# A change to a kernel

A Trainium2 kernel in Tile for eight cores. Each change is traced through the code before it is run; then its result is given, and at the end why.

## The inputs

From the reference program:

~~~python
D_MODEL = 1024
BATCH = 1
SEQ = 512
DEPTH = 1
CHUNK = 128
SGU_HEADS = 8
SGU_HEAD_DIM = D_MODEL // SGU_HEADS
SGU_WIDTH = SGU_HEADS * SGU_HEAD_DIM
POOL_WINDOWS = (2, 4, 8, 16)
POOL_GROUPS = len(POOL_WINDOWS)
POOL_WIDTH = D_MODEL
POOL_GROUP_DIM = POOL_WIDTH // POOL_GROUPS
N_BRANCHES = 2
SPLIT_SGU = 2 * SGU_WIDTH
SPLIT_POOL = SPLIT_SGU + POOL_WIDTH
IN_WIDTH = SPLIT_POOL + N_BRANCHES * D_MODEL
N_EXPERTS = 16
N_EXPERT_GROUPS = 4
EXPERTS_PER_GROUP = N_EXPERTS // N_EXPERT_GROUPS
TOP_K = 2
D_EXPERT = D_MODEL // 2
N_MOD = 6
EPS = 1e-6
kernel_name = 'hybrid_sgu_pool_grouped_moe_adaln'
_drawn_inputs = setup_float32
def setup_float32(seed: int = 0) -> dict:
    key = jax.random.key(0)
    ks = jax.random.split(key, 24)
    f32 = jnp.float32
    nrm = lambda k, shape, s: jax.random.normal(k, shape, f32) * s
    L, D = DEPTH, D_MODEL
    return {
        'x': nrm(ks[0], (BATCH, SEQ, D), 1.0),
        'c': nrm(ks[1], (BATCH, D), 1.0),
        'w_ada': nrm(ks[2], (L, D, N_MOD * D), 0.5 * D ** -0.5),
        'b_ada': nrm(ks[3], (L, N_MOD * D), 0.02),
        'norm_mix_g': 1.0 + nrm(ks[4], (L, D), 0.02),
        'w_in': nrm(ks[5], (L, D, IN_WIDTH), D ** -0.5),
        'v_norm_g': 1.0 + nrm(ks[6], (L, SGU_WIDTH), 0.02),
        'sgu_w': nrm(ks[7], (L, SGU_HEADS, CHUNK, CHUNK), CHUNK ** -0.5),
        'sgu_b': 1.0 + nrm(ks[8], (L, SGU_HEADS, CHUNK), 0.1),
        'pool_w': nrm(ks[9], (L, POOL_GROUPS, POOL_GROUP_DIM, POOL_GROUP_DIM), POOL_GROUP_DIM ** -0.5),
        'pool_scale': 1.0 + nrm(ks[10], (L, POOL_WIDTH), 0.1),
        'w_branch_a': nrm(ks[11], (L, SGU_WIDTH, D), SGU_WIDTH ** -0.5),
        'w_branch_b': nrm(ks[12], (L, POOL_WIDTH, D), POOL_WIDTH ** -0.5),
        'w_out': nrm(ks[13], (L, D, D), D ** -0.5),
        'norm_ffn_g': 1.0 + nrm(ks[14], (L, D), 0.02),
        'router_w': nrm(ks[15], (D, N_EXPERTS), D ** -0.5),
        'router_bias': nrm(ks[16], (N_EXPERTS,), 0.01),
        'w_exp_gate': nrm(ks[17], (L, N_EXPERTS, D, D_EXPERT), D ** -0.5),
        'w_exp_up': nrm(ks[18], (L, N_EXPERTS, D, D_EXPERT), D ** -0.5),
        'w_exp_down': nrm(ks[19], (L, N_EXPERTS, D_EXPERT, D), D_EXPERT ** -0.5),
        'final_norm_g': 1.0 + nrm(ks[20], (D,), 0.02),
    }
def setup_float32(seed=0):
    import zlib
    import numpy as np
    out = dict(_drawn_inputs(seed))
    spreads = {}
    factors = {'norm_mix_g': 6.159,
     'v_norm_g': 17.753,
     'final_norm_g': 8.116,
     'norm_ffn_g': 8.0,
     'router_bias': 4.248}
    for name, (base, spread) in spreads.items():
        noise = np.random.default_rng([zlib.crc32(name.encode()), seed]).standard_normal(out[name].shape)
        drawn = base * np.exp(spread * noise) if base else spread * noise
        out[name] = jnp.asarray(drawn.astype(out[name].dtype))
    for name, factor in factors.items():
        out[name] = (out[name] * factor).astype(out[name].dtype)
    return out
def setup_inputs():
    return {k: jnp.asarray(v).astype(jnp.bfloat16) for k, v in setup_float32(0).items()}
~~~

## The kernel

This version passes the check below. Parts that the changes do not touch are left out, as marked.

~~~python
import numpy as np
import ml_dtypes
from contextlib import ExitStack
import concourse.bass as bass
from concourse import mybir
AF = mybir.ActivationFunctionType
OP = mybir.AluOpType
AX = mybir.AxisListType
BF = mybir.dt.bfloat16
F32 = mybir.dt.float32
F16 = mybir.dt.float16
GROUP = [list(range(8))]
EPS = 1e-6
SYNC = mybir.DependencyInfo(mybir.DependencyClass.Sync, mybir.DependencyReason.DATA)
ALL = ("core_a", "core_b", "hbm")
QUAD = ("core_a", "core_b")
C = 160
NS = 4 * C
def input_shard_spec():
    return {
        "c": (None, ALL),
        "w_ada": (None, ALL, None),
        "norm_ffn_g": (None, ALL),
        "v_norm_g": (None, ALL),
        "sgu_w": (None, ALL, None, None),
        "sgu_b": (None, ALL, None),
        "pool_w": (None, QUAD, None, "hbm"),
        "pool_scale": (None, ALL),
        "w_branch_a": (None, None, ALL),
        "w_branch_b": (None, None, ALL),
        "w_out": (None, None, ALL),
        "router_w": (ALL, None),
        "w_exp_gate": (None, QUAD, None, "hbm"),
        "w_exp_up": (None, QUAD, None, "hbm"),
        "w_exp_down": (None, QUAD, "hbm", None),
        "final_norm_g": (ALL,),
    }
def _const_tables():
    bf = ml_dtypes.bfloat16
    i = np.arange(128)
    ident = np.eye(128, dtype=np.float32)
    causal_t = (i[:, None] <= i[None, :]).astype(np.float32)
    before = (i[:, None] < i[None, :]).astype(np.float32)
    ones = np.ones((128, 128), np.float32)
    mats = np.concatenate([ident, causal_t, before, ones], axis=1).astype(bf)
    band = np.zeros((4, 128, 4, 128), np.float32)
    for g, w in enumerate((2, 4, 8, 16)):
        d = i[None, :] - i[:, None]
        inside = ((d >= 0) & (d < w)).astype(np.float32)
        first = inside / np.minimum(i + 1, w)[None, :].astype(np.float32) - ident
        hi = first.astype(bf).astype(np.float32)
        band[g, :, 0] = hi
        band[g, :, 1] = first - hi
        band[g, :, 2] = inside / w - ident
        dp = d + 128
        band[g, :, 3] = ((dp >= 0) & (dp < w)).astype(np.float32) / w
    band = band.reshape(4 * 128, 512).astype(bf)
    slot_id = (512 * np.arange(4)[:, None] + np.arange(C)[None, :] + 1).reshape(-1)
    iota = np.broadcast_to(slot_id, (128, NS)).astype(np.float16)
    base = np.broadcast_to(np.tile(512 * np.arange(4) + 1, 4) / 128.0, (128, 16)).astype(np.float16)
    tie = np.where(np.arange(4)[:, None] <= np.arange(4)[None, :], -1e-30, 0.0).reshape(-1)
    low = (np.arange(4)[None, :] < np.arange(4)[:, None]).astype(np.float32).reshape(-1)
    small = np.concatenate([tie, low]).astype(np.float32)
    small = np.concatenate([np.broadcast_to(small, (128, small.size)), slot_id.reshape(5, 128).T], axis=1)
    parts = (mats, iota, base, small.astype(np.float32))
    bits = [np.ascontiguousarray(a).view(np.uint16) for a in parts]
    return np.ascontiguousarray(np.concatenate(bits, axis=1)).view(bf), band
def kernel(tc, ins, outs):
    nc = tc.nc
    V, S, T, G = nc.vector, nc.scalar, nc.tensor, nc.gpsimd
    out = outs[0]
    tab_np, band_np = _const_tables()
    tab_d = nc.inline_tensor(tab_np, name="tab_c")
    band_d = nc.inline_tensor(band_np, name="band_c")
    es = ExitStack()
    sb = es.enter_context(tc.sbuf_pool(name="sb", bufs=1))
    wk = es.enter_context(tc.sbuf_pool(name="wk", bufs=2))
    pm = es.enter_context(tc.psum_pool(name="pm", bufs=8))
    def bank(shape=(128, 512), name="mm", dtype=F32):
        return pm.tile(list(shape), dtype, name=name, tag="mm")
    def after(dma, *insts):
        for i in insts:
            tc.add_manual_dep(dma.ins, i.ins.name, SYNC, reason="load order")
        return dma
    S.preload_act_table(AF.Gelu_apprx_tanh)
    cT = sb.tile([128, 1], BF, name="cT")
    nc.sync.dma_start(cT[:], ins["c"][0, :].rearrange("(p o) -> p o", o=1))
    wada = sb.tile([128, 6144], BF, name="wada", tag="wada")
    for m in range(2):
        nc.sync.dma_start(wada[:, m * 1024 : (m + 1) * 1024], ins["w_ada"][0, :, m * 1024 : (m + 1) * 1024])
    TW = 512 + NS + 16 + 74
    tab = sb.tile([128, TW], BF, name="tab")
    nc.sync.dma_start(tab[:, 0:128], tab_d[:, 0:128])
    ident, causal_t, before, ones = (tab[:, k * 128 : (k + 1) * 128] for k in range(4))
    iota = tab[:, 512 : 512 + NS].bitcast(F16)
    c_base = tab[:, 512 + NS : 528 + NS].bitcast(F16)
    small = tab[:, 528 + NS : TW].bitcast(F32)
    c_tie, c_low, c_pi = small[:, 0:16], small[:, 16:32], small[:, 32:37]
    x = sb.tile([128, 4, 1024], BF, name="x", tag="big0")
    def load_x(ch):
        return nc.sync.dma_start(x[:, ch, :], ins["x"][0, ch * 128 : (ch + 1) * 128, :])
    load_x(0)
    load_x(1)
    bmix = sb.tile([128, 2, 8], BF, name="bmix")
    nc.sync.dma_start(bmix[:], ins["b_ada"][0, 0:2048].rearrange("(m p j) -> p m j", m=2, j=8))
    gmix = sb.tile([128, 8], BF, name="gmix")
    nc.sync.dma_start(gmix[:], ins["norm_mix_g"][0, :].rearrange("(p j) -> p j", j=8))
    load_x(2)
    pid = nc.sync.partition_id()
    grp = pid // 2
    tpid = T.partition_id()
    tgrp = tpid // 2
    win_v = ins["w_in"][0, :, :].rearrange("(p j) e -> p j e", j=8)
    def win_tile(name, n):
        return sb.tile([128, 8, n], BF, name=name, tag=name)
    w_v, w_p, w_u, w_ga, w_gb = (
        win_tile(nm, n) for nm, n in (("w_v", 128), ("w_p", 128), ("w_u", 128), ("w_ga", 128), ("w_gb", 128))
    )
    hh8 = sb.tile([128, 8, 512], BF, name="hh8", tag="hh8")
    hl8 = sb.tile([128, 8, 512], F16, name="hl8", tag="hl8")
    hh = [hh8[:, j, :] for j in range(8)]
    hl = [hl8[:, j, :] for j in range(8)]
    band = sb.tile([128, 4, 128], BF, name="band")
    wpool = sb.tile([128, 2, 128], BF, name="wpool")
    rows2 = sb.tile([2, 128], BF, name="rows2")
    rows5 = sb.tile([5, 128], BF, name="rows5")
    sguw = sb.tile([128, 128], BF, name="sguw")
    sgub = sb.tile([128, 128], BF, name="sgub")
    wb, wa, wo = (sb.tile([128, 8, 128], BF, name=nm) for nm in ("wb", "wa", "wo"))
    rw = sb.tile([128, 16], BF, name="rw")
    rbias = sb.tile([128, 16], BF, name="rbias")
    fgrow = sb.tile([128, 128], BF, name="fgrow")
    paced = []
    def load(dst, src, *deps):
        paced.append(after(nc.sync.dma_start(dst, src), *deps, *paced[-3:-2]))
    def load_win(t, col, *deps):
        load(t[:], win_v[:, :, bass.ds(col, t.shape[2])], *deps)
    def load_kp(t, name):
        load(t[:], ins[name][0, :, :].rearrange("(p j) e -> p j e", j=8))
    wgu, wd = {}, {}
    def load_gate_up(e, *deps, tag=None):
        if tag:
            t = sb.tile([128, 2, 8, 256], BF, name=f"wgu{e}", tag=tag)
        else:
            t = r_p[:].rearrange("p r f -> p (r f)")[:, e * 4096 : (e + 1) * 4096]
            t = t.rearrange("p (i j f) -> p i j f", i=2, j=8)
        for i, nm in enumerate(("w_exp_gate", "w_exp_up")):
            load(t[:, i], ins[nm][0, e, :, :].rearrange("(p j) f -> p j f", j=8), *deps)
        wgu[e] = t
    def load_down(es_, tag):
        t = sb.tile([128, len(es_), 2, 1024], BF, name=f"wd{es_[0]}", tag=tag)
        for n, e in enumerate(es_):
            load(t[:, n], ins["w_exp_down"][0, e, :, :].rearrange("(a p) d -> p a d", p=128))
            wd[e] = t[:, n]
    def loads_1(dep):
        load_win(w_v, pid * 128 + 1024, dep)
        load_win(w_p, pid * 128 + 2048)
        load_win(w_u, pid * 128)
        load(tab[:, 128:], tab_d[:, 128:])
        nc.sync.dma_start(sguw[:], ins["sgu_w"][0, 0, :, :])
        nc.sync.dma_start(sgub[:], ins["sgu_b"][0, 0, :].partition_broadcast(128))
        nc.sync.dma_start(rows2[0:1, :], ins["v_norm_g"][:, :])
        nc.sync.dma_start(rows2[1:2, :], ins["pool_scale"][:, :])
        load(wada[:, 2048:4096], ins["w_ada"][0, :, 2048:4096])
        load(wada[:, 4096:6144], ins["w_ada"][0, :, 4096:6144])
        load(band[:], band_d[bass.ds(grp * 128, 128), :].rearrange("p (k q) -> p k q", k=4))
        nc.sync.dma_start(wpool[:], ins["pool_w"][0, 0, :, :].rearrange("(j p) e -> p j e", p=128))
        load_win(w_ga, pid * 128 + 3072)
        load_win(w_gb, pid * 128 + 4096)
        nc.sync.dma_start(rows5[0:1, :], ins["norm_ffn_g"][:, :])
        nc.sync.dma_start(
            rows5[1:5, :], ins["b_ada"][0, 2048:6144].rearrange("(m q) -> m q", m=4)[:, bass.ds(pid * 128, 128)]
        )
        load_kp(wa, "w_branch_a")
        load_kp(wb, "w_branch_b")
        load_kp(wo, "w_out")
        nc.sync.dma_start(rw[:], ins["router_w"][:, :])
        nc.sync.dma_start(rbias[:], ins["router_bias"][:].partition_broadcast(128))
        nc.sync.dma_start(fgrow[:], ins["final_norm_g"][:].partition_broadcast(128))
    r_mod = sb.tile([128, 8, 16], F32, name="r_mod")
    r_m2 = sb.tile([128, 8, 4], F32, name="r_m2")
    r_st = sb.tile([128, 8, 24], F32, name="r_st")
    r_ya = sb.tile([128, 8, 1024], BF, name="r_ya")
    r_yb = [sb.tile([128, 8, 512], BF, name=f"r_yb{i}") for i in range(2)]
    r_p = sb.tile([128, 8, 1024], BF, name="r_p")
    r_mg = [sb.tile([128, 8, 256], BF, name=f"r_mg{i}") for i in range(4)]
    r_sl = sb.tile([128, 8, 16], F32, name="r_sl")
    r_rt = sb.tile([128, 8, 68], F32, name="r_rt")
    r_x = sb.tile([128, 8, C], BF, name="r_x")
    r_y = sb.tile([128, 8, C], BF, name="r_y")
    r_o = [sb.tile([128, 8, 128], BF, name=f"r_o{i}") for i in range(4)]
    r_ss = sb.tile([128, 8, 4], F32, name="r_ss")
    shared = [r_mod, r_m2, r_st, r_ya, *r_yb, r_p, *r_mg, r_sl, r_rt, r_x, r_y, *r_o, r_ss]
    dests = [r_mod, r_m2, r_st, r_ya, *r_yb, r_p, *r_mg, r_sl, r_rt, r_x, r_y, *r_o, r_ss]
    class Exchange:
        def __init__(self, cc, tiles):
            self.cc, self.sem = cc, {id(t): s for t, s in zip(tiles, cc.sems)}
        def run(self, dst, src, **pattern):
            sem = self.sem[id(dst)]
            flat = dst[:].rearrange("p r f -> p (r f)") if "sizes" in pattern else dst[:]
            inc = self.cc.remote_dma_broadcast_einops(flat, src, remote_sem=sem, **pattern)
            self.cc.wait_inc(sem, inc, acquire=[dst[:]])
        def gather(self, dst, src):
            self.run(dst, src, repeat="R p f -> S p R f")
        def gather_pj(self, dst, src):
            self.run(dst, src, repeat="R (q j) f -> S (R q) (j f)", sizes={"j": 8})
        def alltoall(self, dst, src):
            self.run(dst, src, rearrange="R p (S d) -> S p R d")
        def alltoall_pj(self, dst, src):
            self.run(dst, src, rearrange="R (q j) (S f) -> S (R q) (j f)", sizes={"j": 8, "S": 8})
    main = es.enter_context(
        tc.collective(replica_groups=GROUP, shared_outs=[t[:] for t in shared], sems=len(dests))
    )
    ex = Exchange(main, dests)
    mhalf = sb.tile([128, 4], F32, name="mhalf")
    G.memset(mhalf[:], -0.5)
    ones32 = sb.tile([128, 128], F32, name="ones32")
    G.memset(ones32[:], 1.0)
    eps1 = sb.tile([128, 1], F32, name="eps1")
    G.memset(eps1[:], EPS)
    def rsqrt(dst, src, n):
        G.tensor_tensor(dst, src, mhalf[:, 0:n], OP.pow)
    def rsqrt_mean(dst, ssq, name):
        l = sb.tile([128, 4], F32, name=name)
        S.activation(l[:], ssq, AF.Ln, scale=1.0 / 1024, bias=eps1[:])
        S.activation(dst, l[:], AF.Exp, scale=-0.5)
    def lo16(ap):
        return ap.bitcast(F16)
    E = mybir.EngineType
    es.enter_context(tc.manual_schedule(engines={E.PE, E.Activation, E.DVE, E.Pool, E.SP}))
    wz = sb.tile([128, 640], BF, name="wz")
    V.memset(wz[:], 0.0)
    cth = sb.tile([128, 1], F32, name="cth")
    S.activation(cth[:], cT[:], AF.Tanh, scale=0.5)
    cact = sb.tile([128, 1], F32, name="cact")
    V.scalar_tensor_tensor(cact[:], cth[:], 1.0, cT[:], OP.add, OP.mult)
    cact2 = sb.tile([128, 2], F16, name="cact2")
    V.tensor_scalar(cact2[:, 0:1], cact[:], 0.5, None, OP.mult)
    V.scalar_tensor_tensor(cact2[:, 1:2], cact[:], 0.5, cact2[:, 0:1], OP.mult, OP.subtract)
    def warm(n, *deps):
        ps = bank(name="warm") if n else None
        for i in range(n):
            mm = T.matmul(ps[:], wz[:, 0:128], wz[:, 128:640], start=True, stop=True)
            if i == 0:
                after(mm, *deps)
    ssx = sb.tile([128, 4], F32, name="ssx")
    junk = sb.tile([128, 1024], BF, name="junk", tag="f2")
    junk2 = sb.tile([128, 1024], BF, name="junk2", tag="ug")
    for ch in (0, 2):
# ... lines 250 to 252 left out
    for m in range(2):
        w = wada[:, m * 1024 : (m + 1) * 1024].rearrange("p (q j) -> p j q", j=8)
        for j in range(8):
            mm = T.matmul(ps_md[:, m * 8 + j, :], w[:, j, :], cact2[:], start=True, stop=True)
        if m == 0:
            after(load_x(3), mm)
    mods = sb.tile([128, 16], F32, name="mods")
    got_mods = V.tensor_reduce(mods[:], ps_md[:], axis=AX.X, op=OP.add)
    ex.gather(r_mod, mods[:])
    loads_1(got_mods)
    V.scalar_tensor_tensor(junk2[:], x[:, 1, :], 1.0, x[:, 1, :], OP.mult, OP.mult, accum_out=ssx[:, 1:2])
    xps = [bank((128, 2, 512), f"xps{i}", BF) for i in range(4)]
    for ch in range(4):
        warm((2, 0, 0, 0)[ch])
        for j in range(8):
            T.transpose(
                xps[j // 2][:, j % 2, ch * 128 : (ch + 1) * 128],
                x[:, ch, :].rearrange("t (p j) -> t j p", j=8)[:, j, :], ident,
            )
    mod1 = sb.tile([128, 16], F32, name="mod1")
    V.tensor_reduce(mod1[:], r_mod[:].rearrange("p r f -> p f r"), axis=AX.X, op=OP.add)
    V.tensor_tensor(mod1[:], mod1[:], bmix[:].rearrange("p m j -> p (m j)"), OP.add)
    amix = sb.tile([128, 8], F32, name="amix")
    V.scalar_tensor_tensor(amix[:], mod1[:, 8:16], 1.0, gmix[:], OP.add, OP.mult)
    sh2 = sb.tile([128, 8, 2], F16, name="sh2")
# ... lines 278 to 280 left out
    msx = sb.tile([128, 4], F32, name="msx")
    rstdx = sb.tile([128, 4], F32, name="rstdx")
    rx = sb.tile([128, 2, 4], F32, name="rx")
    dgh = sb.tile([128, 4, 128], BF, name="dgh")
    dgl = sb.tile([128, 4, 128], F16, name="dgl")
    ps_v = bank(name="ps_v")
    vb = sb.tile([128, 128], F32, name="vb")
    ps_vb = bank((128, 128), "ps_vb")
    for k in range(8):
        for i in range(2):
            T.matmul(
                ps_vb[:], sh2[:, k, i : i + 1].to_broadcast([128, 128]), w_v[:, k, :],
                start=(k == 0 and i == 0), stop=(k == 7 and i == 1),
            )
    late = 4
    hk = sb.tile([128, 512], F32, name="hk", tag="f0")
    for n, k in enumerate((0, 2, late, 6, 1, 3, 5, 7)):
        ps = xps[k // 2][:, k % 2, :]
        if k == late:
            S.activation(hk[:], ps, AF.Copy, scale=amix[:, k : k + 1])
            continue
        S.activation(hh[k], ps, AF.Copy, scale=amix[:, k : k + 1])
# ... lines 303 to 321 left out
    rxh = sb.tile([128, 4], BF, name="rxh")
# ... lines 323 to 328 left out
    def shift_col(n, w):
        for k in range(8):
            T.matmul(ps_sc[:, n, :], w[:, k, :], sh2[:, k, :], start=(k == 0), stop=(k == 7))
    shift_col(0, w_u)
    vpre = sb.tile([128, 4, 128], F32, name="vpre", tag="f0")
    vg = sb.tile([128, 4, 128], F32, name="vg", tag="vg")
    st = sb.tile([128, 24], F32, name="st")
    for ch in range(4):
# ... lines 337 to 341 left out
    for ch in range(4):
        got_st = V.bn_stats(st[:, ch * 6 : ch * 6 + 6], vg[:, ch, :])
    ex.gather(r_st, st[:])
    pTh = sb.tile([128, 4, 128], BF, name="pTh")
    pTl = sb.tile([128, 4, 128], F16, name="pTl")
    for ch in range(4):
        ps = bank((128, 128))
# ... lines 349 to 356 left out
    def chan_major(w, ps=None, ks=range(8)):
        ps = ps or bank()
        for k in ks:
            for i, h in enumerate((hh, hl)):
                T.matmul(ps[:], w[:, k, :], h[k], start=(k == 0 and i == 0), stop=(k == 7 and i == 1))
        return ps
# ... lines 363 to 365 left out
    rrow = sb.tile([128, 512], F32, name="rrow", tag="rrow")
    S.activation(rrow[:], ps_rr[:], AF.Copy)
    ps_q = bank()
    for ch in range(4):
# ... lines 370 to 382 left out
    wsT = sb.tile([128, 128], BF, name="wsT")
    scol = sb.tile([128, 3], F32, name="scol")
    V.tensor_reduce(scol[:, 0:1], ps_sc[:, 0, :], axis=AX.X, op=OP.add)
    mv = sb.tile([128, 4, 2], F32, name="mv")
    for ch in range(4):
        V.bn_aggr(mv[:, ch, :], r_st[:, :, ch * 6 : ch * 6 + 6])
    vv = sb.tile([128, 4], F32, name="vv")
    V.tensor_scalar(vv[:], mv[:, :, 1], EPS, None, OP.add)
    rstdv = sb.tile([128, 4], F32, name="rstdv")
    rsqrt(rstdv[:], vv[:], 4)
    pq = sb.tile([128, 1024], BF, name="pq", tag="qh")
# ... lines 394 to 396 left out
    vn = sb.tile([128, 4, 128], F32, name="vn", tag="f0")
    vnh = sb.tile([128, 4, 128], BF, name="vnh")
    vnl = sb.tile([128, 4, 128], F16, name="vnl")
    for ch in range(4):
# ... lines 401 to 404 left out
    cols2 = sb.tile([128, 2], F32, name="cols2")
    V.tensor_copy(cols2[:], prow2[:])
    vng, psc = cols2[:, 0:1], cols2[:, 1:2]
    upre = sb.tile([128, 512], F32, name="upre", tag="f1")
    V.tensor_tensor(upre[:], ps_u[:], rrow[:], OP.mult)
    ug = sb.tile([128, 512], F32, name="ug", tag="ug")
    S.activation(ug[:], upre[:], AF.Gelu_apprx_tanh, bias=scol[:, 0:1])
    ps_s = bank()
    for ch in range(4):
# ... lines 414 to 416 left out
    sg = sb.tile([128, 512], F32, name="sg", tag="f2")
# ... lines 418 to 421 left out
    ya = sb.tile([128, 1024], BF, name="ya", tag="ya")
# ... lines 423 to 440 left out
    mods2 = sb.tile([128, 32], F32, name="mods2")
# ... lines 442 to 445 left out
    cols5 = sb.tile([128, 5], F32, name="cols5")
# ... lines 447 to 449 left out
    for ch in range(4):
        T.transpose(ps_x[:, ch * 128 : (ch + 1) * 128], x[:, ch, bass.ds(tpid * 128, 128)], ident)
    xT = sb.tile([128, 512], BF, name="xT")
    S.activation(xT[:], ps_x[:], AF.Copy)
    chan_major(w_ga, ps_ga, range(2, 4))
    for hf in range(2):
        ps = bank((128, 256))
# ... lines 457 to 463 left out
        yb = sb.tile([128, 512], BF, name=f"yb{hf}")
# ... lines 465 to 467 left out
    def gate(n, ps):
        pre = sb.tile([128, 512], F32, name=f"gpre{n}", tag=f"f{n}")
        V.tensor_tensor(pre[:], ps[:], rrow[:], OP.mult)
        t = sb.tile([128, 512], F32, name=f"gate{n}")
        S.activation(t[:], pre[:], AF.Tanh, scale=0.5, bias=scol[:, n + 1 : n + 2])
        return t
# ... lines 474 to 476 left out
    mod = sb.tile([128, 4], F32, name="mod")
    V.tensor_reduce(mod[:], r_m2[:].rearrange("p r f -> p f r"), axis=AX.X, op=OP.add)
    V.tensor_tensor(mod[:], mod[:], bown, OP.add)
    shf, gf = mod[:, 1:2], mod[:, 3:4]
    gmh = sb.tile([128, 1], F32, name="gmh")
    V.tensor_scalar(gmh[:], mod[:, 0:1], 0.5, None, OP.mult)
    gp = sb.tile([128, 1], F32, name="gp")
    V.scalar_tensor_tensor(gp[:], mod[:, 2:3], 1.0, gffn, OP.add, OP.mult)
    ident32 = sb.tile([128, 128], F32, name="ident32")
    G.tensor_copy(ident32[:], ident)
    rwg = sb.tile([128, 16], F32, name="rwg")
    rw32 = sb.tile([128, 16], F32, name="rw32")
    V.tensor_copy(rw32[:], rw[:])
    V.tensor_scalar(rwg[:], rw[:], gp[:], None, OP.mult)
    shb = sb.tile([128, 128], F32, name="shb")
    V.tensor_scalar(shb[:], ones, shf, None, OP.mult)
    gfd = sb.tile([128, 128], BF, name="gfd")
# ... lines 494 to 501 left out
    m2 = sb.tile([128, 512], F32, name="m2", tag="f2")
    V.scalar_tensor_tensor(m2[:], ta[:], 1.0, ps_a[:], OP.add, OP.mult)
    for qt in range(4):
# ... lines 505 to 510 left out
        m1 = sb.tile([128, 128], F32, name=f"m1_{qt}")
        V.scalar_tensor_tensor(m1[:], tb[:, c], 1.0, ps_b[:], OP.add, OP.mult)
        V.tensor_tensor(m1[:], m1[:], m2[:, c], OP.add)
        mg = sb.tile([128, 256], BF, name=f"mg{qt}")
# ... lines 515 to 519 left out
    slp = sb.tile([128, 16], F32, name="slp")
# ... lines 521 to 523 left out
    shl = sb.tile([128, 16], F32, name="shl")
    warm(4)
    x1 = sb.tile([128, 512], F32, name="x1", tag="vg")
    rt = sb.tile([128, 4, 17], F32, name="rt")
    sq = sb.tile([128, 128], F32, name="sq")
    ps_lg = bank((128, 4, 16), "ps_lg")
    ps_x2 = [bank((128, 128), f"ps_x2{i}") for i in range(4)]
    def out_proj(qt):
        c = slice(qt * 128, (qt + 1) * 128)
        ps_o = bank((128, 128))
        for k in range(8):
            for i in range(2):
                r = r_mg[qt][:, k, i * 128 : (i + 1) * 128]
                T.matmul(ps_o[:], wo[:, k, :], lo16(r) if i else r, start=(k == 0 and i == 0), stop=(k == 7 and i == 1))
        V.scalar_tensor_tensor(x1[:, c], ps_o[:], gmh[:], xT[:, c], OP.mult, OP.add)
    def partials(qt):
        xq = x1[:, qt * 128 : (qt + 1) * 128]
        T.matmul(ps_lg[:, qt, :], xq, rwg[:], start=(qt == 0), stop=True, skip_group_check=True)
        T.matmul(ps_x2[qt][:], xq, ident32[:], start=True, stop=True)
        S.activation(sq[:], ps_x2[qt][:], AF.Square, accum_out=rt[:, qt, 16:17])
    out_proj(0)
    for qt in range(1, 4):
# ... lines 546 to 548 left out
    got_rt = V.tensor_copy(rt[:, :, 0:16], ps_lg[:])
    ex.gather(r_rt, rt[:].rearrange("p c e -> p (c e)"))
    V.tensor_reduce(shl[:], r_sl[:].rearrange("p r f -> p f r"), axis=AX.X, op=OP.add)
    load_gate_up(1, got_rt)
    load_gate_up(2, tag="hh8")
    R = sb.tile([128, 4, 17], F32, name="R")
    rv = r_rt[:].rearrange("p r (c e) -> p c e r", c=4)
    V.tensor_reduce(R[:, :, 16:17], rv[:, :, 16:17, :], axis=AX.X, op=OP.add)
    got_R = V.tensor_reduce(R[:, :, 0:16], rv[:, :, 0:16, :], axis=AX.X, op=OP.add)
    def t4(name, n=4, dt=F32):
        return sb.tile([128, 4, n], dt, name=name)
    rstd2 = sb.tile([128, 4], F32, name="rstd2")
    rsqrt_mean(rstd2[:], R[:, :, 16], "ln2")
    lg = t4("lg", 16)
    V.tensor_tensor(lg[:], R[:, :, 0:16], rstd2[:].unsqueeze(2).to_broadcast([128, 4, 16]), OP.mult)
    V.tensor_tensor(lg[:], lg[:], shl[:].unsqueeze(1).to_broadcast([128, 4, 16]), OP.add)
    mx = sb.tile([128, 4], F32, name="mx")
    V.tensor_reduce(mx[:], lg[:], axis=AX.X, op=OP.max)
    V.tensor_tensor(lg[:], lg[:], mx[:].unsqueeze(2).to_broadcast([128, 4, 16]), OP.subtract)
    ez = t4("ez", 16)
    S.activation(ez[:], lg[:], AF.Exp)
    x1n = sb.tile([128, 4, 128], BF, name="x1n")
    for ch in range(4):
        S.activation(x1n[:, ch, :], ps_x2[ch][:], AF.Copy, scale=rstd2[:, ch : ch + 1])
    S.preload_act_table(AF.Silu)
    sm = sb.tile([128, 4], F32, name="sm_")
    got_sm = V.tensor_reduce(sm[:], ez[:], axis=AX.X, op=OP.add)
    sel = t4("sel", 16)
    V.tensor_tensor(
        sel[:], rbias[:].unsqueeze(1).to_broadcast([128, 4, 16]), sm[:].unsqueeze(2).to_broadcast([128, 4, 16]), OP.mult
    )
    V.tensor_tensor(sel[:], sel[:], ez[:], OP.add)
    s4 = sel[:].rearrange("p c (g e) -> p (c g) e", g=4)
    pair = sb.tile([128, 16, 6], F32, name="pair")
    V.tensor_tensor(pair[:, :, 0:2], s4[:, :, 0::2], s4[:, :, 1::2], OP.add)
    V.tensor_tensor(
        pair[:, :, 2:6].rearrange("p g (a b) -> p g a b", a=2),
        s4[:, :, 0:2].unsqueeze(3).to_broadcast([128, 16, 2, 2]),
        s4[:, :, 2:4].unsqueeze(2).to_broadcast([128, 16, 2, 2]), OP.add,
    )
    score = t4("score")
    V.tensor_reduce(score[:].rearrange("p c g -> p (c g)"), pair[:], axis=AX.X, op=OP.max)
    E4 = sb.tile([128, 4, 4, 4], F32, name="E4")
    V.tensor_tensor(
        E4[:], score[:].unsqueeze(3).to_broadcast([128, 4, 4, 4]),
        score[:].unsqueeze(2).to_broadcast([128, 4, 4, 4]), OP.subtract,
    )
    V.tensor_tensor(
        E4[:], E4[:], c_tie.rearrange("p (a b) -> p a b", a=4).unsqueeze(1).to_broadcast([128, 4, 4, 4]), OP.is_gt
    )
    Mb = sb.tile([128, 16], BF, name="Mb")
    V.tensor_reduce(Mb[:].rearrange("p (c g) -> p c g", c=4), E4[:], axis=AX.X, op=OP.min)
    Mf = Mb[:]
    warm(8)
    warm(13, got_R)
    ps_k = bank((128, 16), "ps_k")
    T.matmul(ps_k[:], ones, c_base, start=True, stop=False)
    T.matmul(ps_k[:], before, Mb[:], start=False, stop=False)
    for d in range(1, 4):
        T.matmul(ps_k[:, 4 * d :], ones, Mb[:, 0 : 16 - 4 * d], start=False, stop=(d == 3))
    Q = sb.tile([128, 16], F32, name="Q")
    V.tensor_tensor(Q[:], ps_k[:], Mf, OP.mult)
    slot = sb.tile([128, 4], F32, name="slot")
    V.tensor_reduce(slot[:], Q[:].rearrange("p (c g) -> p c g", c=4), axis=AX.X, op=OP.add)
    P = sb.tile([128, 4, NS], BF, name="P", tag="big0")
    for ch in range(4):
        V.tensor_scalar(P[:, ch, :], iota, slot[:, ch : ch + 1], None, OP.is_equal)
    xs = sb.tile([128, 4, 2, C], BF, name="xs")
    ps_xs = [bank((128, C), f"ps_xs{g}") for g in range(4)]
    for ch in range(4):
        for g in range(4):
            T.matmul(ps_xs[g][:], x1n[:, ch, :], P[:, ch, g * C : (g + 1) * C], start=(ch == 0), stop=(ch == 3))
    for g in range(4):
        two = ps_xs[g][:].unsqueeze(1).to_broadcast([128, 2, C])
        if g % 2:
            got_xs = S.activation(xs[:, g, :, :], two, AF.Identity, scale=gp[:], bias=shf)
        else:
            V.tensor_scalar(xs[:, g, :, :], two, gp[:], shf, OP.mult, OP.add)
    warm(7)
    ex.alltoall_pj(r_x, xs[:].rearrange("p g h c -> p (g h c)"))
    load_gate_up(3, got_xs, tag="hl8")
    load_down([0, 1, 2], "wada")
    load_down([3], "wd3")
    tmp = sb.tile([128, 16, 4], F32, name="tmp")
    selg, pg = t4("selg"), t4("pg")
    Mx = Mf.unsqueeze(2).to_broadcast([128, 16, 4])
    for src, dst in ((sel, selg), (ez, pg)):
        V.tensor_tensor(tmp[:], src[:].rearrange("p c (g e) -> p (c g) e", g=4), Mx, OP.mult)
        V.tensor_reduce(dst[:], tmp[:].rearrange("p (c g) e -> p c e g", c=4), axis=AX.X, op=OP.add)
    ca = sb.tile([128, 4, 4, 4], F32, name="ca")
    cb = sb.tile([128, 4, 4, 4], F32, name="cb")
    other = selg[:].unsqueeze(2).to_broadcast([128, 4, 4, 4])
    mine = selg[:].unsqueeze(3).to_broadcast([128, 4, 4, 4])
    V.tensor_tensor(ca[:], other, mine, OP.is_equal)
    lowb = c_low.rearrange("p (a b) -> p a b", a=4).unsqueeze(1).to_broadcast([128, 4, 4, 4])
    V.tensor_tensor(ca[:], ca[:], lowb, OP.mult)
    V.tensor_tensor(cb[:], other, mine, OP.is_gt)
    V.tensor_tensor(ca[:], ca[:], cb[:], OP.add)
    rk = t4("rk")
    V.tensor_reduce(rk[:], ca[:], axis=AX.X, op=OP.add)
    cw = t4("cw")
    V.scalar_tensor_tensor(cw[:], rk[:], 1.5, pg[:], OP.is_lt, OP.mult)
    cs = sb.tile([128, 4], F32, name="cs")
    V.tensor_reduce(cs[:], cw[:], axis=AX.X, op=OP.add)
    V.reciprocal(cs[:], cs[:])
    cwb = t4("cwb", 4, BF)
    V.tensor_tensor(cwb[:], cw[:], cs[:].unsqueeze(2).to_broadcast([128, 4, 4]), OP.mult)
    cwr = sb.tile([128, 4, C], BF, name="cwr")
    cw4 = sb.tile([4, C], BF, name="cw4")
    Pg = P[:].rearrange("p a (g c) -> p a g c", g=4)
    def weight_rows():
        ps = bank((4, C))
        for ch in range(4):
            T.matmul(
                ps[:], cwb[:, ch, :], Pg[:, ch, bass.ds(tgrp, 1), :].rearrange("p o c -> p (o c)"),
                start=(ch == 0), stop=(ch == 3),
            )
        S.activation(cw4[:], ps[:], AF.Copy)
    def spread_rows():
        for e2 in range(2):
            ps = bank((128, 2, C))
            for e in range(2):
                one = ident[0:4, 2 * e2 + e : 2 * e2 + e + 1].to_broadcast([4, 128])
                T.matmul(ps[:, e, :], one, cw4[:], start=True, stop=True)
            S.activation(cwr[:, 2 * e2 : 2 * e2 + 2, :], ps[:], AF.Copy)
    dg2 = sb.tile([128, 4, 128], F16, name="dg2")
    srow = sb.tile([128, 640], F16, name="srow")
    PT = sb.tile([128, 5, 512], BF, name="PT")
    def slot_rows():
        for ch in range(4):
            V.tensor_scalar(dg2[:, ch, :], ident, slot[:, ch : ch + 1], None, OP.mult)
        ps = bank()
        T.matmul(ps[:], ones, dg2[:].rearrange("p a b -> p (a b)"), start=True, stop=True)
        S.activation(srow[:, 0:512], ps[:], AF.Copy)
    aT = []
    def expert_in(e, a):
        ps = bank((128, 2, C))
        for i in range(2):
            for k in range(8):
                T.matmul(
                    ps[:, i, :], wgu[e][:, i, k, a * 128 : (a + 1) * 128], r_x[:, k, :], start=(k == 0), stop=(k == 7)
                )
        return ps
    def expert_act(e, a, ps):
        sgl = wk.tile([128, C], BF, name="sgl")
        S.activation(sgl[:], ps[:, 0, :], AF.Silu)
        su = wk.tile([128, C], BF, name="su")
        V.tensor_tensor(su[:], sgl[:], ps[:, 1, :], OP.mult)
        act = sb.tile([128, C], BF, name=f"act{e}{a}")
        V.tensor_tensor(act[:], su[:], cwr[:, e, :], OP.mult)
        aT.append(act)
    first = [expert_in(0, a) for a in range(2)]
    weight_rows()
    slot_rows()
    spread_rows()
    for a in range(2):
        expert_act(0, a, first[a])
    for e in range(1, 4):
        for a in range(2):
            expert_act(e, a, expert_in(e, a))
            for t in range(5):
                if t % 3 == e - 1 and a == 0:
                    V.tensor_scalar(PT[:, t, :], srow[:, 0:512], c_pi[:, t : t + 1], None, OP.is_equal)
    yt = sb.tile([128, 8, C], BF, name="yt")
    for i, (d0, n) in enumerate(((0, 3), (3, 3), (6, 1), (7, 1))):
        py = bank((128, n, C))
        for d, k in [(d, k) for d in range(n) for k in range(7)] + [(d, 7) for d in range(n)]:
            T.matmul(
                py[:, d, :], wd[k // 2][:, k % 2, (d0 + d) * 128 : (d0 + d + 1) * 128], aT[k][:],
                start=(d == 0 and k == 0), stop=(k == 7), skip_group_check=True,
            )
        if i % 2:
            S.activation(yt[:, d0 : d0 + n, :], py[:], AF.Copy)
        else:
            V.tensor_copy(yt[:, d0 : d0 + n, :], py[:])
    warm(9)
    S.preload_act_table_set("natural_log_exp_and_others")
    ex.alltoall(r_y, yt[:].rearrange("p s c -> p (s c)"))
    ys = sb.tile([128, 4, C], BF, name="ys")
    ry = r_y[:].rearrange("p (g h) c -> p g h c", h=2)
    for g in (0, 2):
        V.tensor_tensor(ys[:, g : g + 2], ry[:, g : g + 2, 0, :], ry[:, g : g + 2, 1, :], OP.add)
    ysf = ys[:].rearrange("p g c -> p (g c)")
    ysT = sb.tile([128, 5, 128], BF, name="ysT")
    for n, ts in enumerate(((0, 1), (2, 3, 4))):
        pz = bank((128, len(ts), 128))
        for i, t in enumerate(ts):
            T.matmul(pz[:, i, :], ysf[:, t * 128 : (t + 1) * 128], gfd[:], start=True, stop=True)
        if n:
            S.activation(ysT[:, 2:5, :], pz[:], AF.Copy)
        else:
            V.tensor_copy(ysT[:, 0:2, :], pz[:])
    for ch in range(4):
        for t in range(5):
            T.matmul(
                ps_x2[ch][:], PT[:, t, ch * 128 : (ch + 1) * 128], ysT[:, t, :],
                start=False, stop=(t == 4), skip_group_check=True,
            )
    sso = sb.tile([128, 4], F32, name="sso")
    snd = [sb.tile([128, 128], BF, name=f"snd{ch}") for ch in range(4)]
    for ch in range(4):
        jk = wk.tile([128, 128], BF, name="jk")
        S.activation(jk[:], ps_x2[ch][:], AF.Square, accum_out=sso[:, ch : ch + 1])
        V.tensor_tensor(snd[ch][:], ps_x2[ch][:], fgrow[:], OP.mult)
    ex.gather(r_ss, sso[:])
    for ch in range(4):
        ex.gather(r_o[ch], snd[ch][:])
    ssr = sb.tile([128, 4], F32, name="ssr")
    V.tensor_reduce(ssr[:], r_ss[:].rearrange("p r c -> p c r"), axis=AX.X, op=OP.add)
    rso = sb.tile([128, 4], F32, name="rso")
    rsqrt_mean(rso[:], ssr[:], "ln3")
    for ch in range(4):
        ot = sb.tile([128, 8, 128], BF, name=f"ot{ch}", tag=("gate0", "gate1", "qh", "ya")[ch])
        if ch % 2:
            S.activation(ot[:], r_o[ch][:], AF.Copy, scale=rso[:, ch : ch + 1])
        else:
            V.tensor_scalar(ot[:], r_o[ch][:], rso[:, ch : ch + 1], None, OP.mult)
        nc.sync.dma_start(out[0, ch * 128 : (ch + 1) * 128, :], ot[:].rearrange("p r d -> p (r d)"))
    es.close()
~~~

## The check

Each version is built for the chip and then run in the instruction-level simulator with its race detector on. The run must end, and the outputs must be finite and agree with the reference within bounds. A version can fail by a data race, a semaphore race, a deadlock, NaN or inf, wrong values, a read of memory that it has not written, or a refusal by the build. The simulator fills memory that was never written with NaN and refuses most reads of bytes that still belong to an earlier tile. Tile gives a tile its slot at its first write; tiles of one tag take their slots in the order in which the code first writes them, while other ready work may be reordered; a deadlock over slots is found when the kernel is built.

## Change 1, to the kernel above

~~~diff
--- before.py
+++ after.py
@@ -16,6 +16,10 @@
 QUAD = ("core_a", "core_b")
 C = 160
 NS = 4 * C
+CX = 512 - C
+NX = 4 * CX
+TX = NX // 128
+I32 = mybir.dt.int32
 def input_shard_spec():
     return {
         "c": (None, ALL),
@@ -61,17 +65,22 @@
     tie = np.where(np.arange(4)[:, None] <= np.arange(4)[None, :], -1e-30, 0.0).reshape(-1)
     low = (np.arange(4)[None, :] < np.arange(4)[:, None]).astype(np.float32).reshape(-1)
     small = np.concatenate([tie, low]).astype(np.float32)
-    small = np.concatenate([np.broadcast_to(small, (128, small.size)), slot_id.reshape(5, 128).T], axis=1)
+    small = np.concatenate([np.broadcast_to(small, (128, small.size)), slot_id.reshape(NS // 128, 128).T], axis=1)
     parts = (mats, iota, base, small.astype(np.float32))
     bits = [np.ascontiguousarray(a).view(np.uint16) for a in parts]
-    return np.ascontiguousarray(np.concatenate(bits, axis=1)).view(bf), band
+    beyond = (512 * np.arange(4)[:, None] + C + np.arange(CX)[None, :] + 1).reshape(-1)
+    iota_x = np.ascontiguousarray(np.broadcast_to(beyond, (128, NX)).astype(np.float16)).view(bf)
+    pi_x = np.ascontiguousarray(beyond.reshape(TX, 128).T).astype(np.float32)
+    return np.ascontiguousarray(np.concatenate(bits, axis=1)).view(bf), band, iota_x, pi_x
 def kernel(tc, ins, outs):
     nc = tc.nc
     V, S, T, G = nc.vector, nc.scalar, nc.tensor, nc.gpsimd
     out = outs[0]
-    tab_np, band_np = _const_tables()
+    tab_np, band_np, iota_np, pi_np = _const_tables()
     tab_d = nc.inline_tensor(tab_np, name="tab_c")
     band_d = nc.inline_tensor(band_np, name="band_c")
+    iota_d = nc.inline_tensor(iota_np, name="iota_c")
+    pi_d = nc.inline_tensor(pi_np, name="pi_c")
     es = ExitStack()
     sb = es.enter_context(tc.sbuf_pool(name="sb", bufs=1))
     wk = es.enter_context(tc.sbuf_pool(name="wk", bufs=2))
@@ -88,14 +97,15 @@
     wada = sb.tile([128, 6144], BF, name="wada", tag="wada")
     for m in range(2):
         nc.sync.dma_start(wada[:, m * 1024 : (m + 1) * 1024], ins["w_ada"][0, :, m * 1024 : (m + 1) * 1024])
-    TW = 512 + NS + 16 + 74
+    TS = NS // 128
+    TW = 512 + NS + 16 + 64 + 2 * TS
     tab = sb.tile([128, TW], BF, name="tab")
     nc.sync.dma_start(tab[:, 0:128], tab_d[:, 0:128])
     ident, causal_t, before, ones = (tab[:, k * 128 : (k + 1) * 128] for k in range(4))
     iota = tab[:, 512 : 512 + NS].bitcast(F16)
     c_base = tab[:, 512 + NS : 528 + NS].bitcast(F16)
     small = tab[:, 528 + NS : TW].bitcast(F32)
-    c_tie, c_low, c_pi = small[:, 0:16], small[:, 16:32], small[:, 32:37]
+    c_tie, c_low, c_pi = small[:, 0:16], small[:, 16:32], small[:, 32 : 32 + TS]
     x = sb.tile([128, 4, 1024], BF, name="x", tag="big0")
     def load_x(ch):
         return nc.sync.dma_start(x[:, ch, :], ins["x"][0, ch * 128 : (ch + 1) * 128, :])
@@ -190,8 +200,6 @@
     r_y = sb.tile([128, 8, C], BF, name="r_y")
     r_o = [sb.tile([128, 8, 128], BF, name=f"r_o{i}") for i in range(4)]
     r_ss = sb.tile([128, 8, 4], F32, name="r_ss")
-    shared = [r_mod, r_m2, r_st, r_ya, *r_yb, r_p, *r_mg, r_sl, r_rt, r_x, r_y, *r_o, r_ss]
-    dests = [r_mod, r_m2, r_st, r_ya, *r_yb, r_p, *r_mg, r_sl, r_rt, r_x, r_y, *r_o, r_ss]
     class Exchange:
         def __init__(self, cc, tiles):
             self.cc, self.sem = cc, {id(t): s for t, s in zip(tiles, cc.sems)}
@@ -208,10 +216,11 @@
             self.run(dst, src, rearrange="R p (S d) -> S p R d")
         def alltoall_pj(self, dst, src):
             self.run(dst, src, rearrange="R (q j) (S f) -> S (R q) (j f)", sizes={"j": 8, "S": 8})
-    main = es.enter_context(
-        tc.collective(replica_groups=GROUP, shared_outs=[t[:] for t in shared], sems=len(dests))
-    )
-    ex = Exchange(main, dests)
+    arrive = [r_mod, r_m2, r_st, r_ya, *r_yb, r_p, *r_mg, r_sl, r_rt, r_x]
+    E = mybir.EngineType
+    es.enter_context(tc.manual_schedule(engines={E.PE, E.Activation, E.DVE, E.Pool, E.SP}))
+    main = tc.collective(replica_groups=GROUP, shared_outs=[t[:] for t in arrive], sems=len(arrive))
+    ex = Exchange(main.__enter__(), arrive)
     mhalf = sb.tile([128, 4], F32, name="mhalf")
     G.memset(mhalf[:], -0.5)
     ones32 = sb.tile([128, 128], F32, name="ones32")
@@ -226,8 +235,6 @@
         S.activation(dst, l[:], AF.Exp, scale=-0.5)
     def lo16(ap):
         return ap.bitcast(F16)
-    E = mybir.EngineType
-    es.enter_context(tc.manual_schedule(engines={E.PE, E.Activation, E.DVE, E.Pool, E.SP}))
     wz = sb.tile([128, 640], BF, name="wz")
     V.memset(wz[:], 0.0)
     cth = sb.tile([128, 1], F32, name="cth")
@@ -606,6 +613,9 @@
     T.matmul(ps_k[:], before, Mb[:], start=False, stop=False)
     for d in range(1, 4):
         T.matmul(ps_k[:, 4 * d :], ones, Mb[:, 0 : 16 - 4 * d], start=False, stop=(d == 3))
+    ps_n = bank((128, 4), "ps_n")
+    for ch in range(4):
+        T.matmul(ps_n[:], ones, Mb[:, ch * 4 : ch * 4 + 4], start=(ch == 0), stop=(ch == 3))
     Q = sb.tile([128, 16], F32, name="Q")
     V.tensor_tensor(Q[:], ps_k[:], Mf, OP.mult)
     slot = sb.tile([128, 4], F32, name="slot")
@@ -613,6 +623,10 @@
     P = sb.tile([128, 4, NS], BF, name="P", tag="big0")
     for ch in range(4):
         V.tensor_scalar(P[:, ch, :], iota, slot[:, ch : ch + 1], None, OP.is_equal)
+    top = sb.tile([128, 1], F32, name="top")
+    V.tensor_reduce(top[:], ps_n[:], axis=AX.X, op=OP.max)
+    flag = sb.tile([128, 1], I32, name="flag")
+    V.tensor_scalar(flag[:], top[:], float(C), None, OP.is_gt)
     xs = sb.tile([128, 4, 2, C], BF, name="xs")
     ps_xs = [bank((128, C), f"ps_xs{g}") for g in range(4)]
     for ch in range(4):
@@ -674,12 +688,100 @@
     dg2 = sb.tile([128, 4, 128], F16, name="dg2")
     srow = sb.tile([128, 640], F16, name="srow")
     PT = sb.tile([128, 5, 512], BF, name="PT")
+    for ch in range(4):
+        V.tensor_scalar(dg2[:, ch, :], ident, slot[:, ch : ch + 1], None, OP.mult)
     def slot_rows():
-        for ch in range(4):
-            V.tensor_scalar(dg2[:, ch, :], ident, slot[:, ch : ch + 1], None, OP.mult)
         ps = bank()
         T.matmul(ps[:], ones, dg2[:].rearrange("p a b -> p (a b)"), start=True, stop=True)
         S.activation(srow[:, 0:512], ps[:], AF.Copy)
+    main.__exit__(None, None, None)
+    over = nc.values_load(flag[0:1, 0:1], min_val=0, max_val=1)
+    def beyond():
+        flat = [t[:].rearrange("p r f -> p (r f)") for t in (r_ya, *r_yb, *r_mg)]
+        Px = [flat[0][:, i * NX : (i + 1) * NX] for i in range(3)] + [flat[6][:, 0:NX]]
+        PTx = [flat[0][:, i * 512 : (i + 1) * 512] for i in range(3 * NX // 512)]
+        PTx += [flat[6][:, i * 512 : (i + 1) * 512] for i in range(TX - len(PTx))]
+        big = flat[0][:, 3 * NX : 3 * NX + 8 * CX].rearrange("p (s c) -> p s c", s=8)
+        acts = [t[:].rearrange("p k n -> p (k n)")[:, i * CX : (i + 1) * CX] for t in (wa, wb, wo, w_u) for i in range(2)]
+        rx2, ry2 = (flat[i][:, 0 : 8 * CX].rearrange("p (r c) -> p r c", r=8) for i in (1, 2))
+        iox, ysx = flat[3][:, 0:NX], flat[3][:, 0:NX]
+        ysTx = flat[4][:, 0:NX].rearrange("p (t d) -> p t d", t=TX)
+        cwx = flat[5][:, 0:NX].rearrange("p (e c) -> p e c", e=4)
+        tmps = [t[:, 4 * CX : 5 * CX] for t in flat[4:6]]
+        pix = sb.tile([128, TX], F32, name="pix")
+        cwx4 = sb.tile([4, CX], BF, name="cwx4")
+        nc.sync.dma_start(iox, iota_d[:, :])
+        nc.sync.dma_start(pix[:], pi_d[:, :])
+        with tc.collective(replica_groups=GROUP, shared_outs=[rx2, ry2], sems=2) as cc:
+            more = Exchange(cc, [rx2, ry2])
+            for ch in range(4):
+                V.tensor_scalar(Px[ch], lo16(iox), slot[:, ch : ch + 1], None, OP.is_equal)
+            for g in range(4):
+                ps = bank((128, CX))
+                for ch in range(4):
+                    T.matmul(
+                        ps[:], x1n[:, ch, :], Px[ch][:, g * CX : (g + 1) * CX], start=(ch == 0), stop=(ch == 3)
+                    )
+                V.tensor_scalar(
+                    big[:, 2 * g : 2 * g + 2, :], ps[:].unsqueeze(1).to_broadcast([128, 2, CX]), gp[:], shf,
+                    OP.mult, OP.add,
+                )
+            more.alltoall_pj(rx2, big.rearrange("p s c -> p (s c)"))
+            ps = bank((4, CX))
+            for ch in range(4):
+                own = Px[ch].rearrange("p (g c) -> p g c", g=4)[:, bass.ds(tgrp, 1), :].rearrange("p o c -> p (o c)")
+                T.matmul(ps[:], cwb[:, ch, :], own, start=(ch == 0), stop=(ch == 3))
+            V.tensor_copy(cwx4[:], ps[:])
+            for e in range(4):
+                ps = bank((128, CX))
+                T.matmul(ps[:], ident[0:4, e : e + 1].to_broadcast([4, 128]), cwx4[:], start=True, stop=True)
+                V.tensor_copy(cwx[:, e, :], ps[:])
+            slot_rows()
+            for t in range(TX):
+                V.tensor_scalar(PTx[t], srow[:, 0:512], pix[:, t : t + 1], None, OP.is_equal)
+            for e in range(4):
+                for a in range(2):
+                    two = []
+                    for i in range(2):
+                        ps = bank((128, CX))
+                        for k in range(8):
+                            T.matmul(
+                                ps[:], wgu[e][:, i, k, a * 128 : (a + 1) * 128], rx2[:, k, :],
+                                start=(k == 0), stop=(k == 7),
+                            )
+                        two.append(ps)
+                    S.activation(tmps[0], two[0][:], AF.Silu)
+                    V.tensor_tensor(tmps[1], tmps[0], two[1][:], OP.mult)
+                    V.tensor_tensor(acts[2 * e + a], tmps[1], cwx[:, e, :], OP.mult)
+            for d in range(8):
+                ps = bank((128, CX))
+                for k in range(8):
+                    T.matmul(
+                        ps[:], wd[k // 2][:, k % 2, d * 128 : (d + 1) * 128], acts[k], start=(k == 0), stop=(k == 7)
+                    )
+                V.tensor_copy(big[:, d, :], ps[:])
+            more.alltoall(ry2, big.rearrange("p s c -> p (s c)"))
+        ry = ry2.rearrange("p (g h) c -> p g h c", h=2)
+        V.tensor_tensor(
+            ysx.rearrange("p (g c) -> p g c", g=4), ry[:, :, 0, :], ry[:, :, 1, :], OP.add
+        )
+        for t in range(TX):
+            ps = bank((128, 128))
+            T.matmul(ps[:], ysx[:, t * 128 : (t + 1) * 128], gfd[:], start=True, stop=True)
+            V.tensor_copy(ysTx[:, t, :], ps[:])
+        for ch in range(4):
+            for t in range(TX):
+                T.matmul(
+                    ps_x2[ch][:], PTx[t][:, ch * 128 : (ch + 1) * 128], ysTx[:, t, :], start=False,
+                    stop=(t == TX - 1), skip_group_check=True,
+                )
+    with tc.If(over != 0):
+        beyond()
+    arrive = [r_y, r_ss, *r_o]
+    tail = es.enter_context(
+        tc.collective(replica_groups=GROUP, shared_outs=[t[:] for t in arrive], sems=len(arrive))
+    )
+    ex = Exchange(tail, arrive)
     aT = []
     def expert_in(e, a):
         ps = bank((128, 2, C))
@@ -706,7 +808,7 @@
     for e in range(1, 4):
         for a in range(2):
             expert_act(e, a, expert_in(e, a))
-            for t in range(5):
+            for t in range(TS):
                 if t % 3 == e - 1 and a == 0:
                     V.tensor_scalar(PT[:, t, :], srow[:, 0:512], c_pi[:, t : t + 1], None, OP.is_equal)
     yt = sb.tile([128, 8, C], BF, name="yt")
@@ -730,19 +832,19 @@
         V.tensor_tensor(ys[:, g : g + 2], ry[:, g : g + 2, 0, :], ry[:, g : g + 2, 1, :], OP.add)
     ysf = ys[:].rearrange("p g c -> p (g c)")
     ysT = sb.tile([128, 5, 128], BF, name="ysT")
-    for n, ts in enumerate(((0, 1), (2, 3, 4))):
+    for n, ts in enumerate((range(2), range(2, TS))):
         pz = bank((128, len(ts), 128))
         for i, t in enumerate(ts):
             T.matmul(pz[:, i, :], ysf[:, t * 128 : (t + 1) * 128], gfd[:], start=True, stop=True)
         if n:
-            S.activation(ysT[:, 2:5, :], pz[:], AF.Copy)
+            S.activation(ysT[:, 2:TS, :], pz[:], AF.Copy)
         else:
             V.tensor_copy(ysT[:, 0:2, :], pz[:])
     for ch in range(4):
-        for t in range(5):
+        for t in range(TS):
             T.matmul(
                 ps_x2[ch][:], PT[:, t, ch * 128 : (ch + 1) * 128], ysT[:, t, :],
-                start=False, stop=(t == 4), skip_group_check=True,
+                start=False, stop=(t == TS - 1), skip_group_check=True,
             )
     sso = sb.tile([128, 4], F32, name="sso")
     snd = [sb.tile([128, 128], BF, name=f"snd{ch}") for ch in range(4)]
~~~

### Trace

1. Hunks in order.
 - Constants `CX`=352, `NX`=1408, `TX`=11, `I32`.
 - Tables: `slot_id.reshape(NS // 128, 128)`; new `iota_x`, `pi_x`, as DRAM `iota_d`, `pi_d`.
 - `TW` and `c_pi` rewritten through `TS`.
 - `shared`/`dests` removed; `main` now covers 14 buffers up to `r_x`, is entered by hand, and follows `manual_schedule`.
 - New PSUM tile `ps_n` (tag "mm"), then `top` and `flag`.
 - `dg2` writes hoisted out of `slot_rows`.
 - `main.__exit__`, `values_load`, `beyond()` inside `tc.If(over != 0)`, new collective `tail` for `r_y`, `r_ss`, `r_o`.
 - Loops use `TS` in place of 5.

2. Table arithmetic. `TS` = 640/128 = 5. `TW` = 512+640+16+64+10 = 1242; the old value is 512+640+16+74 = 1242. `small` spans 74 bf16 = 37 fp32, so `small[:, 32 : 32 + TS]` is 32:37 as before. `range(2, TS)` is 2,3,4 and `stop=(t == TS - 1)` is t == 4. These hunks change nothing in value. `iota_x` is (128, 1408) fp16 viewed as bf16, `pi_x` is (128, 11) fp32; both match the destinations `iox` and `pix`.

3. Do the collective keys still resolve? `Exchange.run` uses `self.sem[id(dst)]`. Up to `ex.alltoall_pj(r_x, ...)` the destinations are `r_mod, r_st, r_ya, r_yb, r_m2, r_p, r_mg, r_sl, r_rt, r_x`, in whatever order the left-out lines send them; all are in the first `arrive`. After it come `r_y`, `r_ss` and `r_o[ch]`, all in the second. `ex` is rebound before `ex.alltoall(r_y, ...)`. No exchange through `ex` falls between the two scopes in the printed lines. `main.__exit__` follows the wait on `r_x` in program order; the experts then only read `r_x`, and `load_gate_up` uses `r_p` as ordinary memory, as it already did. `es` closes `tail` first, then `manual_schedule`, then the pools, so nesting is correct.

4. `E` moved: it is defined before `manual_schedule` and nothing later needs the old position. The memsets of `mhalf`, `ones32`, `eps1` now fall under the manual schedule, on Pool, before any printed use by `rsqrt` or `rsqrt_mean`. The memsets read no tile, so they are unlikely to block a consumer.

5. PSUM slots around `ps_n`. Eight slots; `ps_x2` holds four to the end. `ps_lg` is free after `got_rt`. Does `ps_n` make a cycle? Tag order is warm, warm, `ps_k`, `ps_n`, `ps_xs[0..3]`. With four rotating slots, `ps_xs` needs all four, so the PE must wait for release of `ps_k` and `ps_n`. `ps_k` is released by `Q`. `ps_n` is released by `V.tensor_reduce(top[:], ps_n[:], ...)`, which stands after `slot` and the `P` comparisons and before the DVE reads of `ps_xs`. None of those DVE instructions needs a `ps_xs` matmul, so the DVE reaches `top` unaided. The wait is finite.

6. Is the count right? ch=0: `start=True`, ones times `Mb[:, 0:4]`; ch=1: columns 4:8 added; ch=3: 12:16, `stop=True`. Every partition holds the four group totals over 512 tokens. The `ps_n` group has its own bank, so the `first_mm` clear, which the Trainium skill's PSUM page gives as the whole bank over the written quadrants, touches no other group. `top` is the maximum; `flag` = (top > 160) as int32 0 or 1, an SBUF write, so the 4-byte rule is not even engaged. Both tensor inputs are legal, one PSUM source at most.

7. Do cores agree on the branch? `Mb` derives from `r_rt`, gathered from all ranks and reduced identically everywhere, plus `r_sl` and `rbias` which are common. The collective inside the branch is therefore entered by all or none. `flag` is written in all partitions before `nc.values_load(flag[0:1, 0:1], ...)` reads it, and Tile supplies the wait.

8. Which branch runs? The kernel before the change keeps only 160 slots per group and passes; a larger group would drop tokens. Some small loss could hide in tolerance, so the branch body is traced too.

9. Body bounds. `flat[0]` has 8192: three `Px` end at 4224, `big` runs 4224 to 7040. `flat[6]` has 2048: `Px[3]` ends at 1408. `PTx`: 3*1408//512 = 8 tiles ending at 4096 in `flat[0]`, below `big`; three more end at 1536 in `flat[6]`. `rx2`, `ry2`: 2816 of 4096. `iox`, `ysTx`, `cwx`: 1408 of 2048; `tmps` 1408:1760, clear of both. `acts`: two pieces of 352 ending at 704 of 1024 in four tiles, eight in all. A bank holds 352*4 = 1408 bytes, below 2048. All fit.

10. Body order. `PTx` overwrites `Px` after the `own` matmuls, same tiles, so write-after-read is tracked. `ysx` overwrites `iox` after the four comparisons. `wa`, `wb`, `wo`, `w_u` have no printed reader after `out_proj`. `big` is refilled after its first send; the source is an operand of that send, a tracked read. `wgu` and `wd` entries exist for 0..3, entry 0 being loaded in unprinted lines. `tmps[0]` is written by ScalarE then read by the DVE, tracked. PSUM in flight: `two` holds two banks, with four rotating.

11. Body shapes. `alltoall_pj`: source [128, 2816], S=8, f=352, j=8, q=16, giving rows 128 and columns 8*352: matches `rx2`. `alltoall`: [128, 8, 352] for `ry2`. Adding into `ps_x2` uses `start=False` after the earlier `start=True` group in each bank; no other matmul touches those banks, so the bits stay set and the tail adds onto it again.

12. If the branch is skipped, does anything later lack a writer? `srow` is written by `slot_rows()` again after `weight_rows()`; `dg2` is written before the branch; `PT`, `ysT`, `ps_x2` do not depend on it. `pix` and `cwx4` are used only inside. `PT` compares `srow[:, 0:512]`, which the second call rewrites with the same numbers. If the branch ran, `srow` is merely rewritten.

13. Activation tables: `Silu` is preloaded before the branch, and the body uses only `Silu` and `Copy`, which the ScalarE page lists as filler in sets. Either path leaves a usable state for the experts.

14. Does `tail` expose `r_y` to early writes? `r_y`, `r_ss`, `r_o` have no printed use before `tail` opens, so a peer's write cannot land on live data. Semaphores of `main`, `cc` and `tail` belong to separate collectives whose waits precede each exit. How a collective closes under `manual_schedule` beside an `If` is not visible; the Trainium skill does not say.

15. SBUF growth is about 44 + 704 + a few bytes plus padding, small.

16. Weighing: no certain fault appears. The riskiest new access is a peer's write into `rx2`/`ry2`, which reuse `r_yb`; it is closed by the new collective declaring `shared_outs=[rx2, ry2]` after `main` exits. Residual risk is a builder refusal or hang around the conditional collective. The forecast is that the version should pass.

Verdict before the run: it passes the check (chance of passing: 66 in 100).

### Result

The version passed the check.

## Why change 1 passed

A near version deadlocked:

~~~text
concourse.bass_interp.DeadlockException: Deadlock detected!
Tile ps_xs3_1062 (needed by I-1066, InstMatmult from kernel.py::630) is waiting for a slot of tag 'mm' of pool 'pm' (bufs=8); all of that tag's slots are held by ps_n_1044, ps_x20_882, ps_x21_883, ps_x22_884, ps_x23_885, ps_xs0_1059, ps_xs1_1060, ps_xs2_1061.
If the tiles on a line above must be live at the same time, raise bufs= for their tag or give some of them another tag.
Core 0, ins I-1067, InstMatmult from kernel.py::630 deadlocked waiting for instruction I-1066, InstMatmult from kernel.py::630 to start in instruction I-1067
[cut]
~~~

From that version to this one:

~~~diff
--- before.py
+++ after.py
@@ -624,4 +624,8 @@
     for ch in range(4):
         V.tensor_scalar(P[:, ch, :], iota, slot[:, ch : ch + 1], None, OP.is_equal)
+    top = sb.tile([128, 1], F32, name="top")
+    V.tensor_reduce(top[:], ps_n[:], axis=AX.X, op=OP.max)
+    flag = sb.tile([128, 1], I32, name="flag")
+    V.tensor_scalar(flag[:], top[:], float(C), None, OP.is_gt)
     xs = sb.tile([128, 4, 2, C], BF, name="xs")
     ps_xs = [bank((128, C), f"ps_xs{g}") for g in range(4)]
@@ -691,8 +695,4 @@
         T.matmul(ps[:], ones, dg2[:].rearrange("p a b -> p (a b)"), start=True, stop=True)
         S.activation(srow[:, 0:512], ps[:], AF.Copy)
-    top = sb.tile([128, 1], F32, name="top")
-    V.tensor_reduce(top[:], ps_n[:], axis=AX.X, op=OP.max)
-    flag = sb.tile([128, 1], I32, name="flag")
-    V.tensor_scalar(flag[:], top[:], float(C), None, OP.is_gt)
     main.__exit__(None, None, None)
     over = nc.values_load(flag[0:1, 0:1], min_val=0, max_val=1)
~~~

The easiest place to break is the PSUM tag "mm" with its 8 slots. `ps_x2` holds four until the tail, so `ps_k`, `ps_n` and `ps_xs[0]` to `ps_xs[3]` share the other four. `ps_xs3` needs a slot that `ps_n` must give back, and `ps_n` is given back by its only reader, `V.tensor_reduce(top[:], ps_n[:], axis=AX.X, op=OP.max)`. Here that line stands right after the `P` comparisons and ahead of every DVE instruction that reads `ps_xs`, so the DVE reaches it with no matmul on `ps_xs` finished.

In the near version the same lines stood after `slot_rows`, behind `V.tensor_scalar(xs[:, g, :, :], two, gp[:], shf, OP.mult, OP.add)`. That instruction needs `ps_xs[0]` complete at ch=3. The PE, in order, was stopped at the first matmul into `ps_xs3`, at ch=0. The message lists the holders: `ps_n`, four `ps_x2`, `ps_xs0` to `ps_xs2`, eight in all. The PE waited on the DVE and the DVE on the PE.

The rule comes from the message and from the code's fixed engine order under `tc.manual_schedule`: a slot's last reader must not be queued behind work that needs the slot's next tile.

On a chip. No chip run of this version is shown, and a pass in the simulator leaves that open.

The trace in hindsight. Step 5 decided it: it counted the four rotating slots and showed `top` releasing `ps_n` before any DVE read of `ps_xs`, which is the exact difference from the near version. No step that bears on the deadlock proved false. Step 14 is false where it says that the waits precede each exit, and step 3 leans on the same idea: `cc.wait_inc`, as it is called here, only declares that the semaphore will gain a count and itself holds no engine. A later access to the acquired buffer waits, and the readers of `r_x` and of `ry2` stand after the exits of `main` and `cc`. Step 16 ranked the peer writes into `rx2` and `ry2` as riskiest, though the near failure lay in step 5's place. Step 10 rested on left-out lines for `wgu[0]`; its wording puts `wd[0]` there too, which is wrong, since `load_down([0, 1, 2], "wada")` is printed. Step 14 left the closing of a collective beside an `If` open. The pass settles that the build accepts the conditional collective and finds no cycle. It does not show which way `over != 0` went, so the values computed by `beyond()` stay unproved by the printed result.

To carry over. When a PSUM tile is added to a tag whose slots are nearly all held, under a manual schedule, place its last reader on its engine's queue before the first instruction that needs a matmul behind the slot it must free. Count the holders at the first write of each later tile of that tag.
